# A change to a kernel

A Trainium2 kernel in raw Bass. Each change is traced through the code before it is run; then its result is given, and at the end why.

## The inputs

From the reference program:

~~~python
D_MODEL = 2048
BATCH = 1
SEQ = 256
DEPTH = 1
F32 = jnp.float32
CHUNK = 64
N_META = 16
N_MIXERS = 3
CONV_WIDTH = 31
MLA_HEADS = D_MODEL // 128
MLA_Q_LORA = D_MODEL // 4
MLA_KV_LORA = D_MODEL // 8
MLA_NOPE = 128
MLA_ROPE = 64
MLA_V = 128
ROPE_THETA = 10000.0
Q_BLOCK = 128
HGRN_HEAD_DIM = 128
HGRN_HEADS = D_MODEL // HGRN_HEAD_DIM
HGRN_BLOCK = 16
N_EXPERTS = 32
N_GROUPS = 4
EXPERTS_PER_GROUP = N_EXPERTS // N_GROUPS
TOP_K = 2
EXPERT_FF = D_MODEL // 4
MOE_BLOCK = 256
DEEPNORM_ALPHA = (2 * DEPTH) ** 0.25
DEEPNORM_BETA = (8 * DEPTH) ** -0.25
N_CONV_LAYERS = len(range(0, DEPTH, N_MIXERS))
N_MLA_LAYERS = len(range(1, DEPTH, N_MIXERS))
N_HGRN_LAYERS = len(range(2, DEPTH, N_MIXERS))
LN_EPS = 1e-5
RMS_EPS = 1e-6
kernel_name = 'hybrid_chunk_causal_conv_mla_hgrn2_moe'
~~~

The reference program's inputs, by name, type and shape:

~~~text
x: float32 [1, 256, 2048]
meta_tokens: float32 [16, 2048]
ln_mix_g: float32 [1, 2048]
ln_mix_b: float32 [1, 2048]
ln_ffn_g: float32 [1, 2048]
ln_ffn_b: float32 [1, 2048]
conv_pw1_w: float32 [1, 2048, 4096]
conv_pw1_b: float32 [1, 4096]
conv_dw_w: float32 [1, 31, 2048]
conv_dw_b: float32 [1, 2048]
conv_ln_g: float32 [1, 2048]
conv_ln_b: float32 [1, 2048]
conv_pw2_w: float32 [1, 2048, 2048]
conv_pw2_b: float32 [1, 2048]
mla_wdq: float32 [0, 2048, 512]
mla_q_norm_g: float32 [0, 512]
mla_wuq: float32 [0, 512, 3072]
mla_wdkv: float32 [0, 2048, 320]
mla_kv_norm_g: float32 [0, 256]
mla_wukv: float32 [0, 256, 4096]
mla_wo: float32 [0, 2048, 2048]
hgrn_w_in: float32 [0, 2048, 8192]
hgrn_lb_logits: float32 [1, 2048]
hgrn_norm_g: float32 [0, 128]
hgrn_wo: float32 [0, 2048, 2048]
router_w: float32 [2048, 32]
router_b: float32 [32]
moe_w_gate: float32 [1, 32, 2048, 512]
moe_w_up: float32 [1, 32, 2048, 512]
moe_w_down: float32 [1, 32, 512, 2048]
~~~

## The kernel

This version passes the check below. Parts that the changes do not touch are left out, as marked.

~~~python
import concourse.bass as bass
from concourse import mybir
from concourse.bass import ds
from contextlib import ExitStack
D = 2048
SEQ = 256
META = 16
LEN = META + SEQ
TAPS = 31
E = 32
GROUPS = 4
PER = E // GROUPS
FF = 512
P = 128
KT = D // P
TT = SEQ // P
SLOTS = 64
# ... lines 18 to 22 left out
RING = 12
# ... lines 24 to 27 left out
QUAD = 4
# ... lines 29 to 36 left out
PIECES = (4, 2)
# ... lines 38 to 40 left out
PAIR_OF = (0, 1, 2, 1)
# ... lines 42 to 44 left out
SQUARED = ((4, 8), (8, 12), (12, 14), (14, 15), (0, 4), (15, 16))
NORMED = ((0, 1), (1, 2), (2, 4), (4, 8), (8, 12), (12, 16))
def build(nc, xT_in, x_in, par_in, w1, w2, b2, ln1_g, ln1_b, ln2_g, ln2_b, rw_in, rb_in, wg, wu, wd, out):
# ... lines 48 to 51 left out
    with ctx:
        def sb(name, shape, dt=f32):
            return ctx.enter_context(nc.sbuf_tensor(name, shape, dt))
        def sem(name):
            return ctx.enter_context(nc.semaphore(name))
# ... lines 57 to 62 left out
        ring_xT = sb("ring", [P, RING * 2048 + KT * LEN])
        ring = ring_xT[:, 0:(RING + 2) * 2048].rearrange("p (s n) -> p s n", n=2048)
# ... lines 65 to 90 left out
        ones = sb("ones", [P, P])
        mean_w = sb("mean_w", [P, P])
        ident = sb("ident", [P, P])
# ... lines 94 to 100 stand in the diff
        logit_parts = glu_sig[:, 0, 0:SEQ]
        norm_tmp = glu_sig[:, 1, 0:TT]
        rb = sb("rb", [P, E])
# ... lines 104 to 130 left out
        h_hi = terms_r[:, 0:16, :].rearrange("p (t b) (a n) -> p t (b a) n", t=TT, a=2)
        h_lo = gain_bias_r[:, :, :].rearrange("p t (k n) -> p t k n", n=P)
        def by_k(t, g):
            return h[:, t, g * 1024:(g + 1) * 1024].rearrange("p (n c) -> p c n", c=8)
        xgT = conv[:, :, :].rearrange("p k (i s) -> p k i s", i=QUAD)
# ... lines 136 to 143 left out
        ps = ctx.enter_context(nc.psum_tensor("ps", [P, 8, 512], f32))
# ... lines 145 to 156 left out
        gfirst = ps[:, 7, small + 2 * TT * GROUPS:small + 2 * TT * GROUPS + TT]
        best_f = ps[:, 7, small + 32:small + 32 + 2 * TT].rearrange("p (t k) -> p t k", t=TT)
        ps_shift, ps_mean, ps_var = ps[:, 5, 0:SEQ], ps[:, 5, 0:SEQ], ps[:, 4, 0:SEQ]
# ... lines 160 to 171 stand in the diff
        w_first_in = [[sem(f"w{c}_piece{q}") for q in range(PIECES[c] - 1)] for c in range(2)]
        w_first_hi, w_first_lo = ([sem(f"{n}{c}_pieces") for c in range(2)] for n in ("w_hi", "w_lo"))
        par_s, x_s, b2_s, gain_s, bias_s, rw_s, rb_s = (
# ... lines 175 to 191 left out
        ones_r_s = sem("ones_r_s")
# ... lines 193 to 209 left out
        rows_ps = sem("rows_ps")
# ... lines 211 to 214 left out
        h_hi_s, h_lo_s = sem("h_hi"), sem("h_lo")
# ... lines 216 to 226 left out
        pT_sb = sem("pT_sb")
        x_ps = sem("x_ps")
        x_sb = sem("x_sb")
        add_ps = sem("add_ps")
# ... lines 231 to 234 left out
        midT_sb = sem("midT_sb")
        y_sb = [sem("y_sb_act"), sem("y_sb_dve")]
        end_ps = sem("end_ps")
# ... lines 238 to 244 stand in the diff
        block = ctx.enter_context(nc.Block())
        def wait(eng, s, value):
            if isinstance(value, int) and value <= 0:
                return
            eng.wait_ge(s, value)
        w1_v = w1.rearrange("(p k) n -> p k n", k=KT)
        DVE_LOWS = (1,)
        def piece(c, q):
            size = KT // PIECES[c]
            return slice(q * size, (q + 1) * size)
# ... lines 255 to 275 left out
        wg_v = wg.rearrange("e (g p c) n -> e g p (c n)", g=2, c=8)
        wu_v = wu.rearrange("e (g p c) n -> e g p (c n)", g=2, c=8)
        wd_v = wd.rearrange("e (f p c) n -> e f p (c n)", p=P, c=2)
        LOADS = [("gate", 0, 0), ("up", 0, 2), ("gate", 1, 4), ("up", 1, 6), ("down", 0, 8), ("down", 1, 10)]
        def landed_before(s):
            return W_CHUNKS // RAW if s < RAW else 0
        def chunk_used(eng, s, items):
            if not (isinstance(items, int) and items <= 0):
# ... lines 284 to 295 stand in the diff
        def expert_of(m):
            return m % E
        def block_of(m):
# ... lines 299 to 312 left out
        def _(sp):
            def first_pieces(c, col, xT_v):
                for q in range(PIECES[c]):
# ... lines 316 to 318 left out
                    landed = w_first_in[c][q] if q < PIECES[c] - 1 else arrived[raw_slot(c)]
                    sp.dma_start(by_rows(ring[:, raw_slot(c), :])[:, ks, :], w1_v[:, ks, ds(col, P)]
                                 ).then_inc(landed, 16)
            def pw1_chunks(i, xT_v=None):
                for c in range(8):
# ... lines 324 to 329 left out
                    sp.dma_start(ring[:, raw_slot(c), :].rearrange("p (k n) -> p k n", k=KT),
                                 w1_v[:, :, ds(col, P)]).then_inc(arrived[raw_slot(c)], 16)
# ... lines 332 to 334 left out
            def pw2_chunk(k):
                n = W1_CHUNKS + k
                low_made(sp, n - RAW)
                sp.dma_start(ring[:, raw_slot(n), :], w2[k * P:(k + 1) * P, :]).then_inc(arrived[raw_slot(n)], 16)
# ... lines 339 to 345 left out
            for dst, src in ((gain_k, ln1_g), (bias_k, ln1_b)):
                sp.dma_start(dst[:, :].rearrange("p (g c) -> p g c", g=2),
                             src.rearrange("o (g p c) -> p (o g) c", g=2, c=8)).then_inc(cols_s, 16)
# ... lines 349 to 361 left out
            for w, at in enumerate(ROWS_AT):
                for part in range(2):
                    for g in range(2):
                        sp.dma_start(rows_r[at + part:at + part + 1, g * 1024:(g + 1) * 1024].bitcast(f32)
# ... lines 366 to 372 stand in the diff
                            sp.wait_ge(freed[last_use(kind, s)], n)
# ... lines 374 to 405 stand in the diff
                        sp.wait_ge(w_used, W_CHUNKS - PARTS + (s - RAW) // 2 + 1)
                    elif (kind, a) == ("up", 0):
                        sp.wait_ge(first_used, n + 1)
# ... lines 409 to 417 stand in the diff
            last = load_last(sp)
            with sp.Fori(1, MID_QUAD) as i:
                quad(i)
            with sp.If(quads > QUADS):
                with sp.Fori(MID_QUAD, late) as i:
                    quad(i)
# ... lines 424 to 430 stand in the diff
            for t, c in ((1, 0), (1, 1), (1, 2), (0, 0), (1, 3), (0, 1), (0, 2), (0, 3)):
                cols = slice(c * 512, (c + 1) * 512)
                sp.wait_ge((out_dve, out_pool)[t], c + 1)
# ... lines 434 to 436 left out
        def _(pool):
# ... lines 438 to 466 left out
            def pool_sum(tile, j):
                part = products_of(j)
                last = isinstance(tile, int) and tile == KT - 1
# ... lines 470 to 473 left out
                nc.gpsimd.tensor_tensor(part[:, 0, :], part[:, 0, :], part[:, 1, :], ALU.add
                                        ).then_inc(pool_steps if last else pooled, 1)
# ... lines 476 to 520 left out
            for n in range(4):
                t, g = n % 2, n // 2
                part = slice(8 * g, 8 * g + 8)
# ... lines 524 to 529 stand in the diff
                cols = slice(c * 512, (c + 1) * 512)
                pool.wait_ge(scaled_r, c + 1)
                nc.gpsimd.tensor_tensor(result[:, 1, cols], result[:, 1, cols], bias[:, cols], ALU.add
                                        ).then_inc(out_pool, 1)
        @block.scalar
        def _(act):
            def preload(func):
                act.preload_act_table(func)
            def high(n, c):
                act.wait_ge(arrived[raw_slot(c)], 16 * (n - c) // RAW + 16 * (c // RAW) + 16)
                wait(act, w_used, n - PARTS + 1)
                nc.scalar.activation(ring_r[:, hi_slot(c), :], ring[:, raw_slot(c), :], ACT.Copy
                                     ).then_inc(w_hi, 1)
            preload(ACT.Sigmoid)
            for c in range(2):
                for q in range(PIECES[c]):
                    ks, last = piece(c, q), q == PIECES[c] - 1
                    if c == 0:
                        act.wait_ge(xT_in_s[q], 16)
                        nc.scalar.activation(x_hi[:, ks, :], xT[:, ks, :], ACT.Copy).then_inc(x_hi_s, 1)
                    act.wait_ge(arrived[raw_slot(c)] if last else w_first_in[c][q], 16)
                    nc.scalar.activation(by_rows(ring_r[:, hi_slot(c), :])[:, ks, :],
                                         by_rows(ring[:, raw_slot(c), :])[:, ks, :], ACT.Copy
                                         ).then_inc(w_hi if last else w_first_hi[c], 1)
# ... lines 554 to 556 left out
            nc.scalar.activation(b2_parts[:, 0, :], b2_cols[:, :], ACT.Copy).then_inc(b2_hi, 1)
            act.wait_ge(par_s, 16)
            def gates_of(i):
                for j in range(4):
                    tile = 4 * i + j
                    last = isinstance(tile, int) and tile == KT - 1
                    at = tile * PAR
                    first = isinstance(tile, int) and tile == 0
                    def gate():
                        act.wait_ge(w_used, 2 * tile + 2)
                        wait(act, made, tile - 1)
                        nc.scalar.activation(glu_sig[:, j % 2, :], ps[:, 2 * PAIR_OF[j] + 1, 0:LEN], ACT.Sigmoid,
                                             bias=par[:, ds(at + 1, 1)]).then_inc(glu_s, 1)
# ... lines 570 to 574 left out
                    else:
                        high(2 * tile + PARTS, 2 * j + PARTS)
                        gate()
                        if isinstance(i, int) and tile == SHIFT_TILES + 1:
                            act.wait_ge(shift_ps, 1)
                            nc.scalar.activation(shift, ps_shift, ACT.Copy, scale=KT / SHIFT_TILES).then_inc(shifted, 1)
# ... lines 581 to 593 left out
                    for m in range(SUMMED):
                        k = DVE_TAPS + BEGUN + m
                        ins = nc.scalar.activation(products_of(j)[:, m, :], u[:, j % 2, k:k + SEQ], ACT.Copy,
                                                   scale=par[:, ds(at + 5 + k, 1)])
# ... lines 598 to 601 left out
                    if isinstance(tile, int) and 0 < tile <= SHIFT_TILES:
                        keep_before(i, j)
            def keep_before(i, j):
                tile = 4 * i + j - 1
                act.wait_ge(taps, tile * TILE_OPS + TILE_OPS)
                nc.scalar.activation(conv[:, ds(tile, 1), :].rearrange("p o t -> p (o t)"),
# ... lines 608 to 614 stand in the diff
            gates_of(KT // 4 - 1)
            for c, (a, b) in enumerate(SQUARED):
                if (a, b) in SHIFTED:
# ... lines 618 to 629 left out
            nc.scalar.activation(minus_root, rstd_c, ACT.Copy, scale=-0.5).then_inc(root_2, 1)
# ... lines 631 to 639 left out
            for w, cols in enumerate((gain_k, bias_k)):
                nc.scalar.activation(ln_parts[:, w, 0, :], cols[:, :], ACT.Copy).then_inc(ln_hi, 1)
# ... lines 642 to 651 left out
            for n in range(4):
                t, half = n // 2, n % 2
                act.wait_ge(hT_ps, n + 1)
                nc.scalar.activation(hT[:, 8 * half:8 * half + 8, t * P:(t + 1) * P],
                                     ps[:, 4 * t + 2 * half:4 * t + 2 * half + 2, :]
                                     .rearrange("p b (k c) -> p (b k) c", c=P), ACT.Copy).then_inc(hT_sb, 1)
            act.wait_ge(logits, 1)
            nc.scalar.activation(logit_parts[:, 0:P], ps[:, 0, 0:P], ACT.Copy).then_inc(logit_sb, 1)
            def high_rows(n):
                t, g = n % 2, n // 2
                act.wait_ge(normed, t + 1)
                nc.scalar.activation(h_hi[:, t, 8 * g:8 * g + 8, :], by_k(t, g), ACT.Copy).then_inc(h_hi_s, 1)
# ... lines 664 to 670 left out
            def copy_x(i):
                chunk_used(act, UP_END, QUAD * i)
                for b in range(8):
                    act.wait_ge(x_ps, 8 * i + b + 1)
                    for k in (2 * b, 2 * b + 1):
                        ins = nc.scalar.activation(xgT[:, k, :, :].rearrange("p i s -> p (i s)"),
# ... lines 677 to 679 left out
            def quad(i, ends=False):
                for q in range(QUAD):
                    n = QUAD * i + q
                    chunk_used(act, UP_END, n + 1)
                    wait(act, mid_done, n)
                    nc.scalar.activation(act_sb, ps_gu[:, q % 2 * 256:q % 2 * 256 + 256], ACT.Silu).then_inc(act_done, 1)
                    if q == QUAD - 1 and ends:
                        break
                    if q == QUAD - 1:
# ... lines 689 to 694 stand in the diff
            act.wait_ge(cols_s, 64)
            copy_x(0)
            quad(0)
            quads = load_quads(act)
            late = load_late(act)
            last = load_last(act)
# ... lines 701 to 707 left out
            quad(last, ends=True)
            act.wait_ge(add_ps, 16 * last + 8)
            for c in range(4):
                act.wait_ge(end_ps, c + 1)
                nc.scalar.activation(y[SLOTS:P, c * 512:c * 512 + 256], ps_y[0:SLOTS, c % 2, 0:256], ACT.Copy
                                     ).then_inc(end_y[0], 1)
                if c == 1:
                    act.wait_ge(gain2_s, 16)
                    for b in range(2):
                        nc.scalar.activation(ps_gain[:, b, :], gain[:, b * 512:(b + 1) * 512], ACT.Copy
                                             ).then_inc(gain_ps, 1)
            act.wait_ge(end_y[0], 3)
            act.wait_ge(end_y[1], 3)
            nc.scalar.activation(ps_gain[:, 2, :], gain[:, 2 * 512:3 * 512], ACT.Copy).then_inc(gain_ps, 1)
            act.wait_ge(rstd_2, 1)
            for c in range(4):
                act.wait_ge(centred_g, c + 1)
                part = result[:, 1, c * 512:(c + 1) * 512]
                nc.scalar.activation(part, part, ACT.Copy, scale=rstd[:, 1:2]).then_inc(scaled_r, 1)
        @block.vector
        def _(dve):
# ... lines 729 to 760 left out
            def make_u(tile):
                j = tile % 4
                dve.wait_ge(glu_s, tile + 1)
                nc.vector.scalar_tensor_tensor(
                    out=u[:, tile % 2, PAD:PAD + LEN], in0=ps[:, 2 * PAIR_OF[j], 0:LEN],
                    scalar=par[:, tile * PAR:tile * PAR + 1], in1=glu_sig[:, tile % 2, :],
                    op0=ALU.add, op1=ALU.mult).then_inc(made, 1)
            def conv_tile(tile):
# ... lines 769 to 773 left out
                for k in range(DVE_TAPS):
# ... lines 775 to 777 left out
                    nc.vector.scalar_tensor_tensor(out=dst, in0=u[:, tile % 2, k:k + SEQ],
                                                   scalar=par[:, at + 5 + k:at + 6 + k], in1=dst,
                                                   op0=ALU.mult, op1=ALU.add).then_inc(taps, 1)
# ... lines 781 to 936 left out
            def pick_slots(i, rank=rank):
                wait(dve, x_ps, 8 * i)
                wait(dve, weighted, i)
                nc.vector.tensor_tensor(
# ... lines 941 to 944 left out
                    .broadcast_to([P, TT, QUAD, SLOTS]), ALU.is_equal).then_inc(picked_s, 1)
# ... lines 946 to 973 left out
            for t in range(TT):
                done(nc.vector.tensor_scalar(weight[:, t, :], hot[:, 0, t, :], gates[:, 0, t:t + 1], None, ALU.mult))
                done(nc.vector.scalar_tensor_tensor(out=weight[:, t, :], in0=hot[:, 1, t, :],
                                                    scalar=gates[:, 1, t:t + 1], in1=weight[:, t, :],
                                                    op0=ALU.mult, op1=ALU.add))
            def add_rows(adds, banks, skip_last=False):
                for k in banks:
                    if skip_last and k % 4 == 3:
                        continue
                    dve.wait_ge(add_ps, adds + k + 1)
                    part = h[:, k // 4, k % 4 * 512:(k % 4 + 1) * 512]
# ... lines 985 to 990 stand in the diff
                nc.vector.scalar_tensor_tensor(out=part, in0=part, scalar=ALPHA, in1=gain_1,
                                               op0=ALU.mult, op1=ALU.mult).then_inc(total_0, 1)
                dve.wait_ge(total_0, 2 * half + 1)
                nc.vector.scalar_tensor_tensor(out=part, in0=bias_1, scalar=ALPHA, in1=part,
                                               op0=ALU.mult, op1=ALU.add).then_inc(total_0, 1)
                dve.wait_ge(total_0, 2 * half + 2)
            def quad(i, ends=False, adds=None):
                if adds is None:
                    adds = 16 * i - 8 if not ends else last_adds
                dve.wait_ge(picked_s, i + 1)
                wait(dve, pT_ps, 2 * i)
                nc.vector.tensor_tensor(
# ... lines 1003 to 1030 stand in the diff
                        nc.vector.tensor_copy(pickT[:, :, :], ps_pT.rearrange("p (t c) -> p t c", t=TT)
                                              ).then_inc(pT_sb, 1)
                    if q == QUAD - 1 and ends:
# ... lines 1034 to 1041 stand in the diff
            late_adds = load_late_adds(dve)
            last = load_last(dve)
            last_adds = load_last_adds(dve)
# ... lines 1045 to 1049 left out
            with dve.Fori(0, QUADS - 1 - MID_QUAD) as i:
                quad(late + i, adds=late_adds + 16 * i)
            quad(last, ends=True)
            adds = 16 * last + 8
# ... lines 1054 to 1057 left out
            def end_add(c):
                cols = slice(c * 512, (c + 1) * 512)
                for t in range(TT):
                    dve.wait_ge(add_ps, adds + 2 * c + t + 1)
# ... lines 1062 to 1064 left out
                for t in range(TT):
                    if c < 3:
                        dve.wait_ge(added, adds - 2 + 2 * c + t + 1)
# ... lines 1068 to 1080 left out
            nc.vector.tensor_scalar(mv[:, :, 1], mv[:, :, 1], LN_EPS, None, ALU.add).then_inc(var_ready, 1)
            def centre(t, c):
                cols = slice(c * 512, (c + 1) * 512)
                src, by = (h[:, t, cols], ps_gain[:, c, :]) if c < 3 else (ps_end[:, t, :], gain[:, cols])
# ... lines 1085 to 1098 left out
            for c in range(5):
                if c < 4:
                    centre(0, c).then_inc(centred_0, 1)
                if c > 0:
                    cols = slice((c - 1) * 512, c * 512)
                    dve.wait_ge(centred_0, c)
                    nc.vector.scalar_tensor_tensor(out=result[:, 0, cols], in0=ps[:, SCALED_BANK[c - 1], :],
                                                   scalar=rstd[:, 0:1], in1=bias[:, cols],
                                                   op0=ALU.mult, op1=ALU.add).then_inc(out_dve, 1)
        @block.tensor
        def _(pe):
            def pw1_piece(c, q, part):
# ... lines 1111 to 1120 left out
                for k in range(ks.start, ks.stop):
                    mm = nc.tensor.matmul(ps[:, c, 0:LEN], w[:, k, :], (x_hi, x_lo, x_hi)[part][:, k, :],
                                          start=(part == 0 and k == 0), stop=(part == 2 and k == KT - 1))
                return mm
            def pw1_part(n, c, bank, part, ks):
# ... lines 1126 to 1131 left out
                for k in ks:
                    mm = nc.tensor.matmul(ps[:, bank, 0:LEN], w[:, k, :], x_part[:, k, :],
# ... lines 1134 to 1141 left out
            def pw1_pass(i, begin=0, shift_at=None):
                for c in range(begin, 8):
# ... lines 1144 to 1153 left out
                    for part in range(3):
                        mm = pw1_part(8 * i + c, c, 2 * PAIR_OF[j] + c % 2, part, range(KT))
# ... lines 1156 to 1159 left out
            for q in range(PIECES[0]):
                for part in range(3):
                    mm = pw1_piece(0, q, part)
# ... lines 1163 to 1166 left out
            for part, q in ((0, 0), (1, 0), (0, 1), (1, 1), (2, 0), (2, 1)):
                mm = pw1_piece(1, q, part)
# ... lines 1169 to 1245 left out
            def keep_clock(count):
                for _ in range(count):
                    mm = nc.tensor.matmul(ps[:, 3, 0:P], ones[:, :], ones[:, :], start=True, stop=True)
                return mm
            pe.wait_ge(sums_sb, 1)
            for t in range(TT):
                for k in range(KT):
                    if k % 4 == 0:
                        pe.wait_ge((raw_0, raw_1)[t], k // 4 + 1)
                    mm = nc.tensor.transpose(ps[:, 4 * t + k // 4, (k % 4) * P:(k % 4 + 1) * P],
# ... lines 1256 to 1258 left out
            for t in range(TT):
                pe.wait_ge(hT_sb, 2 + 2 * t)
                for k in range(KT):
                    cg = k % 4
                    mm = nc.tensor.matmul(ps[cg * E:(cg + 1) * E, t, 0:P], rw[:, k * E:(k + 1) * E],
# ... lines 1264 to 1266 left out
            for t in range(TT):
                mm = nc.tensor.transpose(ps[:, 2, t * P:(t + 1) * P], logit_parts[:, t * P:(t + 1) * P], ident[:, :])
# ... lines 1269 to 1277 left out
            def gather(i, banks):
                pe.wait_ge(picked_s, i + 1)
                for b in banks:
                    wait(pe, x_sb, 8 * i + b - 1)
                    for kk in range(2):
                        for at, (part, t) in enumerate(((h_hi, 0), (h_hi, 1), (h_lo, 0), (h_lo, 1))):
                            mm = nc.tensor.matmul(ps_x[:, b % 2, kk * 256:(kk + 1) * 256],
                                                  part[:, t, 2 * b + kk, :],
                                                  pick[:, t, :, :].rearrange("p i s -> p (i s)"),
                                                  start=(at == 0), stop=(at == 3))
                    mm.then_inc(x_ps, 1)
            def rows_part(half):
                pe.wait_ge(ln_rows_s, 128)
                pe.wait_ge(pairs_s, 1)
                wait(pe, total_0, 2 * half)
                for at, bank in zip(ROWS_AT, ROWS_BANK):
                    for nb in range(2):
                        cols = slice(half * 1024 + nb * 512, half * 1024 + (nb + 1) * 512)
                        mm = nc.tensor.matmul(ps[:, bank + nb, :], ones_r[at:at + 2, :], rows_r[at:at + 2, cols],
                                              start=True, stop=True)
                mm.then_inc(rows_ps, 1)
            def landed(s, n):
                pe.wait_ge(arrived[s], 16 * (landed_before(s) + n) + 16)
            def combine(rows, pairs, adds, banks):
                pe.wait_ge(y_sb[0], rows)
                pe.wait_ge(y_sb[1], rows)
                pe.wait_ge(pT_sb, pairs)
                for k in banks:
                    t, cb = k // 4, k % 4
                    wait(pe, added, adds + max(k - 1, 0))
                    nc.tensor.matmul(ps_add[:, k % 2, :], pickT[:, t, :], y[:, cb * 512:(cb + 1) * 512],
                                     start=True, stop=True).then_inc(add_ps, 1)
            def combine_last(rows, pairs, adds, banks):
                pe.wait_ge(y_sb[0], rows)
                pe.wait_ge(y_sb[1], rows)
                pe.wait_ge(pT_sb, pairs)
                for k in banks:
# ... lines 1315 to 1317 left out
                    else:
                        dst = ps_add[:, k % 2, :]
                        pe.wait_ge(added, adds + (0, 0, 1, 1, 3, 3, 4)[k])
                    nc.tensor.matmul(dst, pickT[:, t, :], y[:, cb * 512:(cb + 1) * 512],
                                     start=(cb < 3), stop=(cb < 3)).then_inc(add_ps, 1)
            def prime_end(adds):
                pe.wait_ge(added, adds)
                for t in range(TT):
                    nc.tensor.matmul(ps_end[:, t, :], ident[:, :], h[:, t, 3 * 512:4 * 512], start=True, stop=False)
            def end_down(c, n):
# ... lines 1328 to 1335 left out
                for f in range(4):
                    for g in range(2):
                        mm = nc.tensor.matmul(ps_y[g * SLOTS:(g + 1) * SLOTS, c % 2, 0:256],
# ... lines 1339 to 1341 left out
                mm.then_inc(end_ps, 1)
            def end_combine(c, adds):
                pe.wait_ge(end_y[0], c + 1)
                pe.wait_ge(end_y[1], c + 1)
                for t in range(TT):
                    if c < 3:
                        pe.wait_ge(added, adds + 2 * max(c - 1, 0) + (t + 1 if c else 0))
                    nc.tensor.matmul(ps_add[:, t, :] if c < 3 else ps_end[:, t, :], pickT[:, t, :],
                                     y[:, c * 512:(c + 1) * 512], start=(c < 3), stop=True).then_inc(add_ps, 1)
            def quad(i, ends=False, adds=None):
                if adds is None:
                    adds = 16 * i - 8 if not ends else last_adds
                for q in range(QUAD):
                    n = QUAD * i + q
                    pair = 2 * i + q // 2
                    combines = q % 2 == 0 and not (q == 0 and isinstance(i, int))
                    early = ends and q == 2
                    if early:
                        prime_end(16 * last)
                        combine_last(n, pair, 16 * i, range(0, 2))
                    wait(pe, act_done, n)
                    wait(pe, mid_done, n)
                    for m in range(4):
                        g, half = m // 2, m % 2
# ... lines 1366 to 1387 stand in the diff
                                    ring[:, pair_of, c * FF + hh * 256:c * FF + (hh + 1) * 256],
# ... lines 1389 to 1403 stand in the diff
                    elif combines:
                        combine(n, pair, (adds, 16 * i)[q // 2], range(0, 4))
                    if q % 2 == 1:
                        pe.wait_ge(weighted, i + 1)
                        wait(pe, pT_sb, pair)
                        for t in range(TT):
                            mm = nc.tensor.transpose(ps_pT[:, t * P:(t + 1) * P],
                                                     pick_w[:, t, q - 1:q + 1, :].rearrange("p i s -> p (i s)"),
                                                     ident[:, :])
                        mm.then_inc(pT_ps, 1)
                    if q == QUAD - 1 and not ends:
                        gather(i + 1, range(0, 4))
                    pe.wait_ge(mid_done, n + 1)
                    wait(pe, midT_sb, n)
                    for c in range(2):
                        src = mid[:, c * P:(c + 1) * P] if ends and q == QUAD - 1 else mid[:, c::2]
                        mm = nc.tensor.transpose(ps_mid[:, c * P:(c + 1) * P], src, ident[:, :])
                    mm.then_inc(midT_ps, 1)
                    if early:
                        combine_last(n, pair, 16 * i, range(4, 8))
                    elif combines:
                        combine(n, pair, (adds, 16 * i)[q // 2], range(4, 8))
                    if q == QUAD - 1 and not ends:
# ... lines 1427 to 1436 stand in the diff
                    wait(pe, y_sb[0], n)
                    wait(pe, y_sb[1], n)
                    for f in range(4):
                        s = 8 + f
                        landed(8 + f // 2 * 2, n)
                        for nb in range(2):
                            for g in range(2):
                                mm = nc.tensor.matmul(ps_y[g * SLOTS:(g + 1) * SLOTS, nb, :],
                                                      midT[:, f % 2, (f // 2) * SLOTS:(f // 2 + 1) * SLOTS],
                                                      ring[:, s, g * 1024 + nb * 512:g * 1024 + (nb + 1) * 512],
# ... lines 1447 to 1452 stand in the diff
            quads = load_quads(pe)
            late = load_late(pe)
            late_adds = load_late_adds(pe)
            last = load_last(pe)
# ... lines 1457 to 1462 left out
            with pe.Fori(0, QUADS - 1 - MID_QUAD) as i:
                quad(late + i, adds=late_adds + 16 * i)
# ... lines 1465 to 1491 left out
~~~

## The check

Each version is built for the chip and then run in the instruction-level simulator with its race detector on. The run must end, and the outputs must be finite and agree with the reference within bounds. A version can fail by a data race, a semaphore race, a deadlock, NaN or inf, wrong values, a read of memory that it has not written, or a refusal by the build. The simulator fills memory that was never written with NaN and refuses most reads of bytes that still belong to an earlier tile.

## Change 1, to the kernel above

~~~diff
--- before.py
+++ after.py
@@ -94,7 +94,7 @@
         ident_alpha = sb("ident_alpha", [P, P])
         b2_cols = sb("b2_cols", [P, KT])
         b2_parts = sb("b2_parts", [P, 2, KT], f32r)
-        ones_r = sb("ones_r", [64, P], f32r)
+        ones_r = sb("ones_r", [P, P], f32r)
         before = sb("before", [P, P], bf16)
         ones_b = sb("ones_b", [P, P], bf16)
         rw = sb("rw", [P, KT * E])
@@ -160,12 +160,12 @@
         ps_end = ps[:, 4:6, :]
         ps_gain = ps[:, 0:3, :]
         SCALED_BANK = (6, 7, 3, 4)
-        ROWS_BANK = (6, 2)
-        ROWS_AT = (0, 32)
+        ROWS_BANK = (4, 6)
+        ROWS_AT = (64, 96)
         ps_gu, ps_mid, ps_pT = ps[:, 0, :], ps[:, 1, 0:256], ps[:, 1, 256:512]
         ps_y, ps_x, ps_add = ps[:, 2:4, :], ps[:, 4:6, :], ps[:, 6:8, :]
         arrived = [sem(f"arrived{s}") for s in range(RING)]
-        arrived_odd = sem("arrived_odd")
+        arrived_odd, arrived_h = sem("arrived_odd"), sem("arrived_h")
         first_used = sem("first_used")
         freed = [sem(f"freed{s}") for s in range(RING)]
         xT_in_s = [sem(f"xT{q}") for q in range(PIECES[0])]
@@ -238,7 +238,7 @@
         end_y = [sem("end_y_act"), sem("end_y_dve")]
         centred_g, scaled_r = sem("centred_g"), sem("scaled_r")
         rstd_2, centred_0, gain_ps = sem("rstd_2"), sem("centred_0"), sem("gain_ps")
-        total_0 = sem("total_0")
+        total_0, h_sum = sem("total_0"), sem("h_sum")
         gain2_s, bias2_s = sem("gain2_in"), sem("bias2_in")
         out_dve, out_pool = sem("out_dve"), sem("out_pool")
         out_s = sem("out_s")
@@ -284,12 +284,12 @@
                 eng.wait_ge(freed[s], items)
         def last_use(kind, s):
             return s // 4 * 4 + 3 if kind != "down" else s + 1
+        def n_is(n, value):
+            return isinstance(n, int) and n == value
         def in_halves(n):
-            return isinstance(n, int) and n == 1
+            return n_is(n, 1) or n_is(n, 2)
         def normed_in(k):
             return [a <= k < b for a, b in NORMED].index(True)
-        def in_advance(n):
-            return isinstance(n, int) and n == 2
         def n_is_first(n):
             return isinstance(n, int) and n == 0
         UP_END, DOWN_END = 7, 11
@@ -366,7 +366,34 @@
                                      .rearrange("o (p c) -> o p c", c=8),
                                      ln_parts[:, w, part, g * 8:(g + 1) * 8].bitcast(f32)).then_inc(ln_rows_s, 16)
             pw2_chunk(KT - 1)
-            def expert_chunks(n, e, q, ends=False):
+            def gate_ahead(m, e, odd):
+                sp.wait_ge(first_used, m)
+                slot = RING if odd else 0
+                sp.dma_start(ring[:, slot:slot + 2, :].rearrange("p a n -> p (a n)"),
+                             wg_v[ds(e, 1), 0, :, :].rearrange("o p n -> (o p) n")
+                             ).then_inc(arrived_odd if odd else arrived[0], 16)
+            def first_up_in_h(e):
+                sp.wait_ge(h_lo_s, 4)
+                sp.dma_start(h[:, :, :].rearrange("p a n -> p (a n)"),
+                             wu_v[ds(e, 1), 0, :, :].rearrange("o p n -> (o p) n")).then_inc(arrived_h, 16)
+            def second_in_halves(e):
+                for half in range(2):
+                    if half == 0:
+                        sp.wait_ge(freed[2], 1)
+                    else:
+                        sp.wait_ge(first_used, 2)
+                    for w_v, slot in ((wg_v, 0), (wu_v, 2)):
+                        src = w_v[ds(e, 1), 0, :, :].rearrange("o p n -> (o p) n")
+                        sp.dma_start(ring[:, slot + half, :], src[:, half * 2048:(half + 1) * 2048]
+                                     ).then_inc(arrived[slot + half], 16)
+            def expert_chunks(n, e, q, after=None, own=False, ends=False):
+                if n_is(n, 1):
+                    first_up_in_h(e)
+                    second_in_halves(e + 1)
+                elif not n_is_first(n) and after is not None:
+                    gate_ahead(n + 1, after, q % 2 == 0)
+                elif own:
+                    gate_ahead(n, e, q % 2 == 1)
                 for kind, a, s in LOADS:
                     if ends and kind == "down":
                         for c in (2 * a, 2 * a + 1):
@@ -374,32 +401,23 @@
                             sp.dma_start(ring[:, 8 + c, :].rearrange("p (f n) -> p f n", f=4),
                                          wd_end[e, :, :, c * 512:(c + 1) * 512]).then_inc(arrived[8 + c], 16)
                         continue
+                    if (kind, a) == ("gate", 0) and not n_is_first(n):
+                        continue
+                    if (kind, a) == ("up", 0) and (n_is(n, 1) or n_is(n, 2)):
+                        continue
                     if a == 1 and kind != "down" and q % 2 == 1:
                         s = {"gate": 6, "up": 4}[kind]
                     w_v = {"gate": wg_v, "up": wu_v, "down": wd_v}[kind]
                     src = w_v[ds(e, 1), a, :, :].rearrange("o p n -> (o p) n")
-                    if (kind, a) == ("gate", 0) and in_advance(n):
+                    if in_halves(n) and kind != "down":
                         continue
-                    if (kind, a) == ("gate", 0) and not n_is_first(n):
-                        odd = q % 2
-                        sp.wait_ge(first_used, n)
-                        s = RING if odd else 0
-                        sp.dma_start(ring[:, s:s + 2, :].rearrange("p a n -> p (a n)"), src
-                                     ).then_inc(arrived_odd if odd else arrived[0], 16)
-                        continue
-                    if in_halves(n) and kind != "down":
+                    if in_halves(n) and (kind, a) == ("down", 0):
                         for half in range(2):
-                            if (a, half) == (0, 1):
-                                sp.wait_ge(first_used, n + 1)
-                            else:
-                                sp.wait_ge(freed[4 * a + 2 + half], n)
-                            sp.dma_start(ring[:, s + half, :], src[:, half * 2048:(half + 1) * 2048]
-                                         ).then_inc(arrived[s + half], 16)
-                            if a == 0:
-                                ahead = wg_v[ds(e + 1, 1), 0, :, :].rearrange("o p n -> (o p) n")
-                                sp.dma_start(ring[:, half, :], ahead[:, half * 2048:(half + 1) * 2048]
-                                             ).then_inc(arrived[half], 16)
-                        continue
+                            sp.wait_ge(freed[6 + half], n)
+                            for part_v, slot in ((wg_v, 4 + n % 2 * 2), (wu_v, 6 - n % 2 * 2)):
+                                part = part_v[ds(e, 1), 1, :, :].rearrange("o p n -> (o p) n")
+                                sp.dma_start(ring[:, slot + half, :], part[:, half * 2048:(half + 1) * 2048]
+                                             ).then_inc(arrived[slot + half], 16)
                     if n_is_first(n) and s < RAW:
                         low_made(sp, W_CHUNKS - RAW + s + 1)
                     elif n_is_first(n):
@@ -409,9 +427,12 @@
                     else:
                         sp.wait_ge(freed[last_use(kind, s)], n)
                     sp.dma_start(ring[:, s:s + 2, :].rearrange("p a n -> p (a n)"), src).then_inc(arrived[s], 16)
+                if n_is_first(n):
+                    gate_ahead(1, after, True)
             def quad(i):
                 for q in range(QUAD):
-                    expert_chunks(QUAD * i + q, expert_of(QUAD * i + q), q)
+                    m = QUAD * i + q
+                    expert_chunks(m, expert_of(m), q, after=expert_of(m + 1))
             quad(0)
             quads = load_quads(sp)
             late = load_late(sp)
@@ -424,7 +445,7 @@
             with sp.Fori(0, QUADS - 1 - MID_QUAD) as i:
                 quad(late + i)
             for q in range(QUAD):
-                expert_chunks(QUAD * last + q, E - QUAD + q, q, ends=(q == QUAD - 1))
+                expert_chunks(QUAD * last + q, E - QUAD + q, q, own=(q > 0), ends=(q == QUAD - 1))
             sp.wait_ge(freed[UP_END], QUAD * last + QUAD)
             sp.dma_start(gain, ln2_g.broadcast_to([P, D])).then_inc(gain2_s, 16)
             sp.dma_start(bias, ln2_b.broadcast_to([P, D])).then_inc(bias2_s, 16)
@@ -524,6 +545,12 @@
                 pool.wait_ge(h_hi_s, n + 1)
                 nc.gpsimd.tensor_tensor(h_lo[:, t, part, :], by_k(t, g), h_hi[:, t, part, :].bitcast(f32),
                                         ALU.subtract).then_inc(h_lo_s, 1)
+            pool.wait_ge(first_used, 3)
+            for n in range(4):
+                t, g = n % 2, n // 2
+                part = slice(8 * g, 8 * g + 8)
+                nc.gpsimd.tensor_tensor(by_k(t, g), h_hi[:, t, part, :].bitcast(f32), h_lo[:, t, part, :].bitcast(f32),
+                                        ALU.add).then_inc(h_sum, 1)
             inverse_root(1 + TT, rstd[:, :], mv[:, :, 1])
             pool.wait_ge(bias2_s, 16)
             for c in range(4):
@@ -608,7 +635,7 @@
                                      running((j + 3) % 4)[1], ACT.Copy).then_inc(kept, 1)
             gates_of(0)
             act.wait_ge(consts, N_CONSTS)
-            nc.scalar.activation(ones_r[:, :], ones[0:64, :], ACT.Copy).then_inc(ones_r_s, 1)
+            nc.scalar.activation(ones_r[:, :], ones[:, :], ACT.Copy).then_inc(ones_r_s, 1)
             gates_of(1)
             with act.Fori(2, KT // 4 - 1) as i:
                 gates_of(i)
@@ -689,6 +716,8 @@
                         copy_x(i + 1)
                     chunk_used(act, DOWN_END, n + 1)
                     wait(act, add_ps, 8 * (2 * i + q // 2))
+                    if n_is(n, 1):
+                        act.wait_ge(rows_ps, 2)
                     half = slice(q % 2 * SLOTS, (q % 2 + 1) * SLOTS)
                     nc.scalar.activation(y[half, 0:1024], ps_y[0:SLOTS, :, :].rearrange("p b n -> p (b n)"), ACT.Copy
                                          ).then_inc(y_sb[0], 1)
@@ -985,6 +1014,7 @@
                     nc.vector.tensor_tensor(part, part, ps_add[:, k % 2, :], ALU.add).then_inc(added, 1)
             def scale_rows(half):
                 dve.wait_ge(rows_ps, half + 1)
+                dve.wait_ge(h_sum, 2 * half + 2)
                 part = h[:, :, half * 1024:(half + 1) * 1024]
                 gain_1, bias_1 = (ps[:, bank:bank + 2, :].rearrange("p (o b) n -> p o (b n)", o=1)
                                   .broadcast_to([P, TT, 1024]) for bank in ROWS_BANK)
@@ -1003,28 +1033,28 @@
                     pick_w[:, :, :, :], pick[:, :, :, :].bitcast(f32),
                     weight[:, :, ds(expert_of(QUAD * i), QUAD)].rearrange("p t (i o) -> p t i o", o=1)
                     .broadcast_to([P, TT, QUAD, SLOTS]), ALU.mult).then_inc(weighted, 1)
-                if isinstance(i, int):
-                    dve.wait_ge(h_lo_s, 4)
-                    scale_rows(0)
                 if not ends:
                     pick_slots(i + 1)
-                if isinstance(i, int):
-                    scale_rows(1)
                 for q in range(QUAD):
                     n = QUAD * i + q
                     pair = 2 * i + q // 2
                     combines = q % 2 == 0 and not (q == 0 and isinstance(i, int))
+                    if ends and q == 2:
+                        add_rows(16 * i, range(0, 2))
                     dve.wait_ge(act_done, n + 1)
                     wait(dve, midT_ps, n)
                     up = 256 - q % 2 * 256
                     nc.vector.tensor_tensor(mid, act_sb, ps_gu[:, up:up + 256], ALU.mult).then_inc(mid_done, 1)
                     if combines:
-                        add_rows((adds, 16 * i)[q // 2], range(0, 4), skip_last=ends and q == 2)
+                        add_rows((adds, 16 * i)[q // 2], range(2 if ends and q == 2 else 0, 4),
+                                 skip_last=ends and q == 2)
                     dve.wait_ge(midT_ps, n + 1)
                     chunk_used(dve, DOWN_END, n)
                     nc.vector.tensor_copy(midT, ps_mid.rearrange("p (c s) -> p c s", c=2)).then_inc(midT_sb, 1)
                     if combines:
                         add_rows((adds, 16 * i)[q // 2], range(4, 8), skip_last=ends and q == 2)
+                    if n_is(n, 1):
+                        scale_rows(0)
                     if q % 2 == 1:
                         dve.wait_ge(pT_ps, pair + 1)
                         wait(dve, add_ps, 8 * pair)
@@ -1034,8 +1064,12 @@
                         break
                     chunk_used(dve, DOWN_END, n + 1)
                     wait(dve, add_ps, 8 * pair)
+                    if n_is(n, 1):
+                        dve.wait_ge(rows_ps, 2)
                     nc.vector.tensor_copy(y[q % 2 * SLOTS:(q % 2 + 1) * SLOTS, 1024:2048],
                                           ps_y[SLOTS:P, :, :].rearrange("p b n -> p (b n)")).then_inc(y_sb[1], 1)
+                    if n_is(n, 1):
+                        scale_rows(1)
             quad(0)
             quads = load_quads(dve)
             late = load_late(dve)
@@ -1366,22 +1400,34 @@
                         s = 4 * g + half
                         odd = g == 0 and q % 2 == 1
                         pair_of = slice(s + 2, RING + s + 1, RING - 2) if odd else slice(s, s + 3, 2)
-                        if in_halves(n) and half == 1:
-                            if g == 1:
-                                landed(s, 0)
-                            landed(s + 2, 0)
-                        elif in_advance(n) and m == 1:
+                        in_h = n_is(n, 1) and g == 0
+                        if in_halves(n) and m == 3:
+                            landed(5, n - 1)
+                            landed(7, n - 1)
+                        elif n_is(n, 2) and m == 1:
                             landed(1, 0)
+                            landed(3, 0)
                         else:
                             if odd:
                                 pe.wait_ge(arrived_odd, 16 * (2 * i + q // 2) + 16)
                             else:
                                 landed(4 * g, n if g == 1 else 2 * i + q // 2)
-                            landed(4 * g + 2, n)
+                            if in_h:
+                                pe.wait_ge(arrived_h, 16)
+                            elif g == 0 and not n_is_first(n):
+                                landed(2, n - 1)
+                            else:
+                                landed(4 * g + 2, n)
                         if q == 0:
                             pe.wait_ge(x_sb, 8 * i + 2 * m + 2)
                         for c in range(4):
-                            for hh in range(2):
+                            for a, w in enumerate((h[:, half, :], ring[:, RING + half, :]) if in_h else ()):
+                                for hh in range(2):
+                                    mm = nc.tensor.matmul(
+                                        ps_gu[hh * SLOTS:(hh + 1) * SLOTS, a * 256:(a + 1) * 256],
+                                        xgT[:, 4 * m + c, q, :], w[:, c * FF + hh * 256:c * FF + (hh + 1) * 256],
+                                        start=(m == 0 and c == 0 and a == 0), stop=False)
+                            for hh in range(0 if in_h else 2):
                                 mm = nc.tensor.matmul(
                                     ps_gu[hh * SLOTS:(hh + 1) * SLOTS, :].rearrange("p (a f) -> p a f", a=2),
                                     xgT[:, 4 * m + c, q, :],
@@ -1389,15 +1435,15 @@
                                     start=(m == 0 and c == 0), stop=(m == 3 and c == 3))
                         if m == 1:
                             mm.then_inc(first_used, 1)
-                        elif half == 1 or n_is_first(n):
+                        elif half == 1 or n_is_first(n) or n_is(n, 1) and m == 2:
                             mm.then_inc(freed[s + 2], 1)
-                        if n_is_first(n) and m < 2:
+                        if n_is_first(n) and m < 3:
                             if m == 0:
                                 pe.wait_ge(h_lo_s, 4)
-                            gather(0, (range(3, 5), range(5, 8))[m])
-                        if n_is_first(n) and m < 2:
-                            rows_part(m)
-                    if isinstance(i, int) and q == 0:
+                            gather(0, (range(3, 5), range(5, 7), range(7, 8))[m])
+                    if n_is(n, 1):
+                        rows_part(0)
+                    if n_is(n, 2):
                         pe.wait_ge(total_0, 4)
                     if early:
                         combine_last(n, pair, 16 * i, range(2, 4))
@@ -1427,10 +1473,11 @@
                         gather(i + 1, range(4, 8))
                     pe.wait_ge(midT_sb, n + 1)
                     if q == QUAD - 1 and ends:
-                        pe.wait_ge(pT_sb, pair + 1)
                         end_down(0, n)
                         for c in range(1, 4):
                             end_down(c, n)
+                            if c == 1:
+                                pe.wait_ge(pT_sb, pair + 1)
                             end_combine(c - 1, 16 * last + 6)
                         end_combine(3, 16 * last + 6)
                         break
@@ -1447,6 +1494,8 @@
                                                       start=(f == 0), stop=(f == 3))
                         if f % 2 == 1:
                             mm.then_inc(freed[s], 1)
+                    if n_is(n, 1):
+                        rows_part(1)
             pe.wait_ge(h_lo_s, 2)
             gather(0, range(0, 3))
             quad(0)
~~~

### Trace

1. Hunks in order.
- `ones_r` grows from 64 to 128 partitions.
- `ROWS_BANK` becomes (4, 6) and `ROWS_AT` becomes (64, 96).
- Semaphores `arrived_h` and `h_sum` are new.
- `in_halves` now covers n=1 and n=2; `in_advance` goes.
- SP gains `gate_ahead`, `first_up_in_h` (DMA into `h`) and `second_in_halves`. The gate and down branches change.
- The SP quads pass `after=`, and the last quad passes `own=`.
- Pool rebuilds `h` from `h_hi + h_lo`.
- ACT and DVE wait for `rows_ps` 2 before the n=1 y copy.
- DVE moves `scale_rows` to n=1 and splits `add_rows` in the last quad.
- PE changes its landing waits, the matmuls for `in_h`, the `freed` increments, the gather split and the `rows_part` sites. It moves the wait on `total_0` to n=2 and the last `pT_sb` wait later.

2. Space and `ones_r`. A tile reserves its bytes on all partitions, so 128 fp32 columns stay 512 bytes. ACT copies `ones[:, :]`, all 128 partitions, so rows 64-65 and 96-97 are written. Operands starting at 64 and 96 with K=2 sit on legal row tiles (0/32/64/96). The definition of `rows_r` is left out.

3. What does `first_used` count? The printed increment is at m==1 of each expert. The kept wait for up of n is `n + 1`, and it must mean that expert n-1's m=1 is done. That needs one increment before expert 0, in a left-out line (the old gate wait of 1 for n=1 agrees). So value 2 means expert 0's m=1 is done, and 3 means expert 1's m=1. Pool's `first_used, 3` is therefore met inside n=1, before `rows_part(0)`. Without the offset there would be a cycle, but the passing waits fix the offset.

4. `h` as a weight buffer. `first_up_in_h` waits `h_lo_s, 4`. Pool's subtractions each waited `h_hi_s`, so both readers of the normed `h` are finished. The DMA writes 4096 columns, matching (c n) = 8·512. PE waits `arrived_h, 16` at m=0 and m=1 and reads `h[:, half, :]`. Pool rewrites `h` after `first_used` 3, after those reads. Pool's own `h_lo` is ordered through PE, which waited `h_lo_s, 4`. `h_hi` and `h_lo` stay alive for the later gathers. Rebuilding from high plus low loses only what the low rounding loses, and the gathers already use that sum.

5. Is gate swapped with up? The old odd slice gives slots s+2 then RING+s, so a=0 is up. The new loop has a=0 → `h` (up) and a=1 → `ring[:, RING + half]` (gate). ACT reads columns 256-511 at q=1, the gate. Start is set only for a=0 on partitions 0-63 and then 64-127; it clears the bank in those quadrants, so the first a=1 write overwrites. Later ones accumulate, and g=1 accumulates onto both.

6. Slots 0-3 for expert 2. Half 0 waits `freed[2]` 1, incremented by expert 0's m=0, which read slots 0 and 2. Half 1 waits `first_used` 2, so slots 1 and 3 are free. PE at n=2, m=0 asks `landed(0, 1)` and `landed(2, 1)`: `arrived[0]` has n=0 and n=2, and `arrived[2]` likewise because n=1 went to `h`. m=1 asks `landed(1, 0)` and `landed(3, 0)`, the first expert arrivals there. At n=3, `landed(2, 2)` is the third arrival. A middle trip keeps n-1.

7. Slots 4-7. n=1 puts gate at 6 and up at 4; n=2 puts gate at 4 and up at 6, matching the slices. SP waits `freed[6 + half], n`. `freed[6]` gets one at n=0 m=2 and, by the new clause, one at n=1 m=2; `freed[7]` gets one each m=3. PE m=2 asks `landed(4, n)` and `landed(6, n)`, one arrival per expert. m=3 asks `landed(5, n - 1)` and `landed(7, n - 1)`: first at n=1, second at n=2. At n=3 SP waits `freed[7]` 3, and whole loads resume.

8. `gate_ahead`. The end of n=0 loads expert 1 to slot RING. n=2 loads 3 with `first_used` 3, after expert 1 left RING, and `arrived_odd` reaches 32 as `16 * 1 + 16` asks. n=3 loads 4 to slot 0 after `first_used` 4, and PE's `landed(0, 2)` is the third arrival. The last quad finds q=0 already loaded by its predecessor, and `own=(q > 0)` loads the other three. The expert agrees if `last` is 7 modulo 8, as `E - QUAD + q` supposes; its loader is left out.

9. Gather split. m=2 needs `x_sb` 6: banks 0-6 have been issued after m=1, so six copies can finish. m=3 needs 8, and b=7 is issued after m=2. `pick_slots(1)` waits `x_ps` 8, met then; PE needs nothing from DVE meanwhile. All closes.

10. Can n=1 lock? PE runs `rows_part(0)`, then the mid transposes. DVE copies midT, then `scale_rows(0)` has `rows_ps` 1 and `h_sum` 2 (g=0 for both t, columns 0-1023). PE does down, then `rows_part(1)` waits `total_0` 2, which `scale_rows(0)` gives. ACT and DVE then pass `rows_ps` 2, DVE runs `scale_rows(1)` with `h_sum` 4, and `total_0` reaches 4. PE waits for that at n=2 after its m loop and before `combine`. No cycle.

11. PSUM for the rows: banks 4-7. Banks 4-5 are `ps_x`; PE held `x_sb` 8 at n=0 m=3, so ACT has left. Banks 6-7 are `ps_add`, first used by the n=2 combine. The quad-1 gather comes at n=3. Routing values in bank 7 are read by DVE before its n=0 work, which PE has waited for through `mid_done` 1. The second `rows_part` starts after DVE finished reading the first.

12. The rows' SBUF. The new waits suggest that `rows_r` shares bytes with `y`. The n=0 copies write `y[0:64]`, away from rows 64 and 96; n=1 copies write `y[64:128]` only after `rows_ps` 2. Both writers carry the wait, on ACT and on DVE.

13. Last quad. DVE now adds k=0,1 before its multiply. PE issues those combines before its m loop, so `add_ps` arrives; k=2 needs `added` +1, which comes earlier now. The adds remain 0,1,2 then 4,5,6. The moved `pT_sb` wait still precedes `end_combine(0)`, the first reader of the new `pickT`. Did it also protect `ps_y` from `end_down(0)`? DVE's earlier y copy was implied by it, but ACT's was not, so waits on y must stand in the left-out head of `end_down`; whether they name both engines is not printed.

14. Weighing. No printed line shows a fault. The riskiest new access is the up matrix in `h`, closed by `h_lo_s` 4, `arrived_h`, `first_used` 3 and `h_sum`. Residual risk lies in the unseen `end_down` waits and the unseen alias of `rows_r`. A pass is forecast.

Verdict before the run: it passes the check (chance of passing: 79 in 100).

### Result

The version failed with a data race.

~~~text
PsumBankConflict: PSUM bank conflict (core 0): Activation WRITE(ps) and the earlier DVE READ(ps) both use PSUM bank 1, partitions 0-31, and nothing orders them: the earlier instruction is DVE instruction #846 and engine Activation is only synchronized with DVE instructions through #845.
Prior Instruction I-3776 : DVE TensorCopy wait:S[add_ps]>=R[DVE_tmp_3760] out=[dt.float32@pickT_set:[[256, 128], [1, 256]]] in=[dt.float32@ps_set+768:[[4096, 128], [1, 256]]]  update:S[pT_sb]++1
Current Instruction I-1808 : ACT Activation out=[dt.float32@ps_set+512:[[4096, 128], [1, 512]]] in=[dt.float32@conv_set+512:[[4096, 128], [1, 512]], 0, 1, 0] func=ActivationFunctionType.Copy  update:S[gain_ps]++1
~~~

## Trying a fix

The current instruction is ACT's `ps_gain` copy for `b` = 1: offset 512 is bank 1. The prior one is DVE's last `pickT` copy, which reads `ps_pT` in the same bank (offset 768). ACT is synchronized only through DVE #845; that copy is #846. Before the change PE waited `pT_sb, pair + 1` ahead of `end_down(0)`, so `end_ps` 2 implied the copy. The change put that wait after `end_down(1)`, which raises `end_ps` to 2 first. ACT must therefore be ordered behind the copy before writing bank 1. The pair is `2 * last + 1`, so the count is `2 * last + 2`. A wait on ACT at the write keeps PE's later wait. Bank 0 is covered through `mid_done`, and bank 2 through `end_y[1]`.

~~~diff
--- before.py
+++ after.py
@@ -743,4 +743,5 @@
                 if c == 1:
                     act.wait_ge(gain2_s, 16)
+                    act.wait_ge(pT_sb, 2 * last + 2)
                     for b in range(2):
                         nc.scalar.activation(ps_gain[:, b, :], gain[:, b * 512:(b + 1) * 512], ACT.Copy
~~~

The new wait orders ACT directly behind DVE's final bank-1 read. That copy needs only `pT_ps` and `add_ps` 16 * last + 8, both supplied by PE before `end_down(0)`, so no cycle arises. `end_down(0)` is already behind both y copies through `act_done`, `mid_done` and `midT_sb`. The added risk is one more runtime count on ACT; a later fault in the ending or wrong values could still have been hidden. Chance of passing: 88 in 100.

The patched version passed the check.

The run confirms that `pT_sb` at `2 * last + 2` orders the bank-1 write, with no second fault behind it; the patched version was not run on a chip. The patch cures the fault. It gives up only ACT's freedom to run its gain copies before DVE's copy. "That copy needs only `pT_ps` and `add_ps`" omits DVE's earlier `midT_ps, n + 1` wait, which PE also meets before `end_down(0, n)`.

## Why change 1 failed

The deciding rule is in the Trainium skill's PSUM page: ACT and DVE accesses to one bank and quadrant at the same time raise `PSUM_COLLISION`, and colliding reads return wrong data. Before the change, PE's earlier `pT_sb` wait kept them apart. An ACT write that lands first would also replace the `ps_pT` values. A chip is thus exposed; how often the timing would meet there was not tested.

The trace in hindsight. Step 13 went wrong. It said the moved wait "still precedes `end_combine(0)`, the first reader of the new `pickT`", and then asked only about `ps_y`. It weighed the wait only for PE's own accesses.

The wait also passed DVE's progress on to whoever waits for `end_ps`. Setting ACT's `act.wait_ge(end_ps, c + 1)`, the slices `ps_gain = ps[:, 0:3, :]` and `ps[:, 1, 256:512]`, and PE's new order side by side shows bank 1 unguarded.

Its worry over `ps_y` was answered by printed lines. ACT's last y copy before `end_down(0)` precedes its next `act_done`, on which DVE's multiply waits, and PE's `midT_sb, n + 1` wait comes after that. The old `pT_sb` wait followed the same multiply on DVE, so step 13's "but ACT's was not" was false, and no wait on y had to stand in the head of `end_down` for it.

Step 14 then placed the residual risk in the waits of `end_down` and in the alias of `rows_r`, and named the load into `h` as the riskiest access. The message bears out none of these, and the patched version passed with those parts as they were. Its sentence "No printed line shows a fault" was false too, since the moved wait, the ACT loop and both bank slices are printed.

To carry over. When a wait moves later on one engine, list the semaphore increments that it used to precede, and check every other engine that relied on those increments for its order, in SBUF and, bank by bank, in PSUM.
